# A change to a kernel

A Trainium2 kernel in Tile for eight cores. Each change is traced through the code before it is run; then its result is given, and at the end why.

## The inputs

From the reference program:

~~~python
D_MODEL = 1024
BATCH = 1
SEQ = 512
DEPTH = 1
D_MIX = D_MODEL
N_DN_HEADS = 4
DN_HEAD_DIM = 128
D_DN = N_DN_HEADS * DN_HEAD_DIM
CONV_K = 4
CHUNK = 64
POOL_WINDOWS = (2, 4, 8, 16)
N_POOL_GROUPS = len(POOL_WINDOWS)
D_POOL = D_MIX - D_DN
POOL_GROUP_DIM = D_POOL // N_POOL_GROUPS
D_IN_PROJ = 4 * D_DN + 2 * N_DN_HEADS + D_POOL
SPLITS = (3 * D_DN, 4 * D_DN, 4 * D_DN + N_DN_HEADS, 4 * D_DN + 2 * N_DN_HEADS)
N_EXPERTS = 32
TOP_K = 4
D_EXPERT = D_MODEL
SWIGLU_LIMIT = 7.0
SWIGLU_ALPHA = 1.702
MOE_BLOCK = 256
RMS_EPS = 1e-6
L2_EPS = 1e-6
kernel_name = 'hybrid_deltanet_pool_moe_block'
_drawn_inputs = setup_float32
def setup_float32(seed: int = 0) -> dict:
    key = jax.random.key(0)
    ks = jax.random.split(key, 18)
    L = DEPTH
    f32 = jnp.float32
    def nrm(k, shape, scale):
        return jax.random.normal(k, shape, f32) * scale
    x = nrm(ks[0], (BATCH, SEQ, D_MODEL), 1.0)
    attn_norm_w = 1.0 + nrm(ks[1], (L, D_MODEL), 0.02)
    w_in = nrm(ks[2], (L, D_MODEL, D_IN_PROJ), D_MODEL ** -0.5)
    conv_w = nrm(ks[3], (L, CONV_K, 3 * D_DN), CONV_K ** -0.5)
    a_log = jnp.log(jax.random.uniform(ks[4], (L, N_DN_HEADS), f32, 1.0, 16.0))
    dt = jnp.exp(jax.random.uniform(ks[5], (L, N_DN_HEADS), f32, math.log(1e-3), math.log(1e-1)))
    dt_bias = dt + jnp.log(-jnp.expm1(-dt))
    dn_norm_w = 1.0 + nrm(ks[6], (L, DN_HEAD_DIM), 0.02)
    pool_w = nrm(ks[7], (L, N_POOL_GROUPS, POOL_GROUP_DIM, POOL_GROUP_DIM), POOL_GROUP_DIM ** -0.5)
    pool_scale = 1.0 + nrm(ks[8], (L, D_POOL), 0.1)
    w_out = nrm(ks[9], (L, D_MIX, D_MODEL), D_MIX ** -0.5)
    ffn_norm_w = 1.0 + nrm(ks[10], (L, D_MODEL), 0.02)
    w_router = nrm(ks[11], (L, D_MODEL, N_EXPERTS), D_MODEL ** -0.5)
    b_router = nrm(ks[12], (L, N_EXPERTS), 0.01)
    w_gate_up = nrm(ks[13], (L, N_EXPERTS, D_MODEL, 2 * D_EXPERT), D_MODEL ** -0.5)
    b_gate_up = nrm(ks[14], (L, N_EXPERTS, 2 * D_EXPERT), 0.01)
    w_down = nrm(ks[15], (L, N_EXPERTS, D_EXPERT, D_MODEL), D_EXPERT ** -0.5)
    b_down = nrm(ks[16], (L, N_EXPERTS, D_MODEL), 0.01)
    final_norm_w = 1.0 + nrm(ks[17], (D_MODEL,), 0.02)
    return {'x': x, 'attn_norm_w': attn_norm_w, 'w_in': w_in, 'conv_w': conv_w,
            'a_log': a_log, 'dt_bias': dt_bias, 'dn_norm_w': dn_norm_w,
            'pool_w': pool_w, 'pool_scale': pool_scale, 'w_out': w_out,
            'ffn_norm_w': ffn_norm_w, 'w_router': w_router, 'b_router': b_router,
            'w_gate_up': w_gate_up, 'b_gate_up': b_gate_up, 'w_down': w_down,
            'b_down': b_down, 'final_norm_w': final_norm_w}
def setup_float32(seed=0):
    import zlib
    import numpy as np
    out = dict(_drawn_inputs(seed))
    spreads = {}
    factors = {'b_gate_up': 8.0, 'b_down': 8.0, 'final_norm_w': 2.871}
    for name, (base, spread) in spreads.items():
        noise = np.random.default_rng([zlib.crc32(name.encode()), seed]).standard_normal(out[name].shape)
        drawn = base * np.exp(spread * noise) if base else spread * noise
        out[name] = __import__('jax').numpy.asarray(drawn.astype(out[name].dtype))
    for name, factor in factors.items():
        out[name] = (out[name] * factor).astype(out[name].dtype)
    return out
def setup_inputs():
    return {k: jnp.asarray(v).astype(jnp.bfloat16) for k, v in setup_float32(0).items()}
~~~

## The kernel

This version passes the check below. Parts that the changes do not touch are left out, as marked.

~~~python
import numpy as np
import concourse.bass as bass
from concourse import masks, mybir
F32 = mybir.dt.float32
F16 = mybir.dt.float16
BF = mybir.dt.bfloat16
I32 = mybir.dt.int32
AF = mybir.ActivationFunctionType
ALU = mybir.AluOpType
ALL = ("core_a", "core_b", "hbm")
CAP = 128
NEG = -1.0e30
# ... lines 13 to 39 left out
def kernel(tc, ins, outs):
    nc = tc.nc
    G8 = [list(range(8))]
# ... lines 43 to 47 left out
    es = ExitStack()
    with es:
        es.enter_context(tc.manual_schedule())
        sb = es.enter_context(tc.sbuf_pool(name="sb", bufs=1))
        ps = es.enter_context(tc.psum_pool(name="ps", bufs=8))
        cur = [0]
        total = 196 * 1024
        def at(shape, dt, name, offset):
            return sb.tile(shape, dt, name=name, offset=offset)
        K = 1024
# ... lines 58 to 80 left out
        def psum(shape, dt=F32, name="pt"):
            return ps.tile(shape, dt, name=name, tag="ps")
# ... lines 83 to 86 left out
        ident, tri_lt, bigM, bigQ, iota1, ones16 = (cd[:, i, :] for i in range(6))
# ... lines 88 to 109 left out
        x1 = keep([64, 1024], F32, "x1")
# ... lines 111 to 114 left out
        idb = keep([128, 128], BF, "idb")
# ... lines 116 to 153 left out
        def ld(out, in_, after=None):
# ... lines 155 to 163 left out
        def load_gu(e, part=range(16), after=None):
# ... lines 165 to 170 left out
        dn = [None] * 4
        def load_dn(e, part=range(8), after=None):
            if dn[e] is None:
                dn[e] = at([128, 8, 1024], BF, f"dn{e}", OFF_DN[e % 2])
            for q in part:
                ld(dn[e][:, q, :], dnw[0, e, q * 128:(q + 1) * 128, :], after)
                after = None
        def load_dn3():
            dn[3] = at([128, 8, 1024], BF, "dn3", OFF_DN[1])
            for q in range(4):
                c = slice(q * 256, (q + 1) * 256)
                ld(dn[3][:, :, c], dnw[0, 3, :, c].rearrange("(k p) c -> p k c", p=128))
# ... lines 183 to 217 left out
        def heat(n, width=512):
            pw = psum([128, 512], F32, "heat")
# ... lines 220 to 225 left out
        id32 = keep([64, 64], F32, "id32")
        id16 = dnp([128, 128], F16, "id16")
        nc.vector.tensor_copy(id16[:], idb[:])
        nc.vector.tensor_copy(id32[:], idb[0:64, 0:64])
# ... lines 230 to 236 left out
        pts = [pt2[k // 2][:, k % 2] for k in range(8)]
# ... lines 238 to 249 left out
        def tr(f):
            for k in range(8):
                nc.tensor.transpose(pts[k][:, f, :], xt[:, f, k * 128:(k + 1) * 128], idb[:])
        def hev(k, eng):
            src = pts[k].rearrange("p a b -> p (a b)")
            if eng == "v":
                nc.vector.tensor_scalar(out=hT[:, k, :], in0=src, scalar1=aT[:, k:k + 1], scalar2=None, op0=ALU.mult)
            else:
                nc.scalar.activation(hT[:, k, :], src, AF.Copy, scale=aT[:, k:k + 1])
        def split(dst, src):
            nc.vector.tensor_copy(dst[:, 0, :], src)
            nc.vector.tensor_tensor(out=dst[:, 1, :], in0=src, in1=dst[:, 0, :], op=ALU.subtract)
# ... lines 262 to 267 left out
        nc.tensor.transpose(pa[:], vecA[:], idb[0:8, 0:8])
# ... lines 269 to 272 left out
        nc.scalar.activation(rx[:], ss[:, 0:4], AF.Ln, scale=1.0 / 1024, bias=cb[:, 0:1])
        nc.scalar.activation(rx[:], rx[:], AF.Exp, scale=-0.5)
# ... lines 275 to 287 left out
        def inproj(n, pt, ks):
            for k in ks:
# ... lines 290 to 301 left out
        def silu_act(n, pc, steps=range(3)):
            w = sg32[n]
            if 0 in steps:
                nc.scalar.activation(w[:], pc[:], AF.Exp, scale=-1.0)
            if 1 in steps:
                nc.scalar.activation(w[:], w[:], AF.Ln, bias=cb[:, 1:2])
            if 2 in steps:
                nc.scalar.activation(w[:], w[:], AF.Exp, scale=-1.0)
# ... lines 310 to 318 left out
        def l2_act(n, pq):
            nc.scalar.activation(sg32[n][:], pq[:], AF.Ln, bias=cb[:, 0:1])
            nc.scalar.activation(rt[n][:], sg32[n][:], AF.Exp, scale=-0.5, bias=cb[:, 2:3] if n == "q" else cb[:, 3:4])
# ... lines 322 to 325 left out
        nc.tensor.transpose(pv[:], vec[:], idb[0:12, 0:12])
# ... lines 327 to 333 left out
        nc.scalar.activation(rxrow[:], pRx[:], AF.Copy)
# ... lines 335 to 352 left out
        nc.vector.tensor_copy(ba[:, :, 0:1], bar[:, :, bass.ds(hsel, 1)])
        nc.vector.tensor_scalar(out=sv(4), in0=bar[:, :, bass.ds(hsel + 4, 1)].rearrange("p a b -> p (a b)"),
                                scalar1=scf[:, 1:2], scalar2=None, op0=ALU.add)
# ... lines 356 to 360 left out
        nc.vector.scalar_tensor_tensor(out=sv(4), in0=sv(4), scalar=0.0, in1=sv(3), op0=ALU.max, op1=ALU.add)
# ... lines 362 to 369 left out
        nc.vector.tensor_tensor(out=nlb, in0=nlb, in1=sv(0), op=ALU.add)
# ... lines 371 to 377 left out
        def rowsum(dst, big, cr=range(4)):
            for c in cr:
                if big is not None:
                    nc.tensor.matmul(C(dst, c), lhsT=ident, rhs=big, start=True, stop=False)
                for a in range(2):
                    nc.tensor.matmul(C(dst, c), lhsT=gbc[:, 4 * a + c, :], rhs=tri_le, start=(big is None and a == 0),
# ... lines 384 to 388 left out
        nc.vector.tensor_tensor(out=sv(11), in0=gcum, in1=nlb, op=ALU.subtract)
        nc.vector.tensor_tensor(out=sv(7), in0=gtot, in1=gcum, op=ALU.subtract)
# ... lines 391 to 402 left out
        def decay_rows(i):
            for c in range(2 * i, 2 * i + 2):
                nc.scalar.activation(D[:, c, :], C(pM, c), AF.Exp, scale=-1.0, bias=s4[:, 11, c:c + 1])
# ... lines 406 to 415 left out
        nc.scalar.activation(sv(13), nlb, AF.Exp, scale=-1.0)
# ... lines 417 to 433 left out
        def evac(i, dst, src):
            if i == 0:
                nc.vector.tensor_copy(dst, src)
            else:
                nc.scalar.activation(dst, src, AF.Copy)
        def mm(i, pairs, name, n=128):
            pt = psum([128, 2, n], F32, name)
            for j in range(2):
                for a, (l, r) in enumerate(pairs):
                    nc.tensor.matmul(pt[:, j, :], lhsT=ident if l is None else l[:, j, :],
                                     rhs=ident if r is None else r[:, j, :], start=(a == 0), stop=(a == len(pairs) - 1))
# ... lines 445 to 451 left out
        for i in range(2):
            for j in range(2):
                nc.tensor.transpose(pt8[i][:, j, :], M8[i][:, j, :], ident)
# ... lines 455 to 459 left out
        for i in range(2):
            nc.gpsimd.tensor_tensor(out=IB8[i][:], in0=B8[i][:], in1=bc2(ident), op=ALU.add)
# ... lines 462 to 487 left out
        for c in range(4):
            nc.tensor.transpose(ptk[:, c, :], C(kn, c), ident)
# ... lines 490 to 510 left out
        for c in range(4):
            nc.scalar.activation(kd[:, c, :], ptk[:, c, :], AF.Copy, scale=s4[:, 9, c:c + 1])
# ... lines 513 to 515 left out
        for i, w in enumerate((1, 2, 4, 8)):
            t = dnp([128, 528], F16, f"pw{i}")
# ... lines 518 to 520 left out
            nc.gpsimd.tensor_tensor(out=t[:, 16:528], in0=a[:, 16:528], in1=a[:, 16 - w:528 - w], op=ALU.add)
# ... lines 522 to 543 left out
        first = True
        for i in range(2):
            pt = psum([128, 2, 128], F32, "pw")
            for j in range(2):
                c = 2 * i + j
                nc.tensor.matmul(pU[:, c, :], lhsT=NN[i][:, j, :], rhs=X3[i][:, j, 128:192], start=first, stop=False,
                                 skip_group_check=True)
                first = False
                nc.tensor.matmul(pU[:, c, :], lhsT=ident, rhs=X1[i][:, j, 128:192], start=False, stop=True,
                                 skip_group_check=True)
            for j in range(2):
                nc.tensor.matmul(pt[:, j, :], lhsT=X3[i][:, j, 0:128], rhs=NN[i][:, j, :], start=True, stop=False)
                nc.tensor.matmul(pt[:, j, :], lhsT=X1[i][:, j, 0:128], rhs=ident, start=False, stop=True)
            wT[i] = dnp([128, 2, 128], F16, f"wT{i}")
            nc.scalar.activation(wT[i][:], pt[:], AF.Copy)
        mixT = at([128, 512], F16, "mixT", 128 * K)
        pw2 = psum([128, 9], BF, "pw2")
        nc.tensor.transpose(pw2[:], vecB[:], idb[0:9, 0:9])
# ... lines 562 to 564 left out
        nc.tensor.transpose(pb[:], bgr[:], idb[0:64, 0:64])
        nc.vector.tensor_copy(bgT[:], pb[:])
        nc.gpsimd.tensor_scalar(out=bgT1[:], in0=bgT[:], scalar1=1.0, scalar2=None, op0=ALU.add)
        nc.gpsimd.tensor_tensor(out=wrf[:], in0=wr[:], in1=fT[:].unsqueeze(2).to_broadcast([128, 8, 32]), op=ALU.mult)
        mr = at([128, 8, 64], F16, "mr", 131 * K)
        sr = at([64, 8, 64], F32, "sr", 132 * K)
        es1 = ExitStack()
        cc = es1.enter_context(tc.collective(replica_groups=G8, shared_outs=[mr[:], sr[:]], sems=1))
# ... lines 573 to 575 left out
        ssb = at([64, 512], F32, "ssb", 129 * K)
        S = None
        def tail(c, vn, S):
            oc = slice(c * 128, (c + 1) * 128)
            if c > 0:
                nc.tensor.matmul(pO[:, oc], lhsT=S[:], rhs=C(qe, c), start=False, stop=False, skip_group_check=True)
            nc.tensor.matmul(pO[:, oc], lhsT=vn[:], rhs=C(QK, c), start=(c == 0), stop=True, skip_group_check=True)
            nc.scalar.activation(osq[:, oc], pO[:, oc], AF.Square)
            last = nc.vector.scalar_tensor_tensor(out=mixT[0:64, oc], in0=pO[:, oc], scalar=dT[0:64, 0:1], in1=s2["v"][0:64, oc],
                                           op0=ALU.mult, op1=ALU.mult)
            nc.tensor.matmul(pss[:, oc], lhsT=onesb[0:64, 0:64], rhs=osq[:, oc], start=True, stop=True)
            nc.scalar.activation(ssb[:, oc], pss[:, oc], AF.Copy)
            return last
# ... lines 589 to 595 left out
        for c in range(4):
            i, j = divmod(c, 2)
            if c > 0:
                nc.tensor.matmul(pU[:, c, :], lhsT=wT[i][:, j, :], rhs=S[:], start=False, stop=True, skip_group_check=True)
            vn = dnp([128, 64], F16, f"vn{c}")
            nc.vector.tensor_copy(vn[:], pU[:, c, :])
            Sc = S
            if c < 3:
                pS = psum([128, 64], F32, "pS")
                nc.tensor.matmul(pS[:], lhsT=kd[:, c, :], rhs=vn[:], start=True, stop=True)
                S = dnp([128, 64], F16, f"S{c}")
                if c == 0:
                    nc.vector.tensor_copy(S[:], pS[:])
                else:
                    nc.vector.scalar_tensor_tensor(out=S[:], in0=Sc[:], scalar=gt[:, c:c + 1], in1=pS[:],
                                                   op0=ALU.mult, op1=ALU.add)
            if c == 0:
                pool_mm(2)
            last = tail(c, vn, Sc)
            if c == 0:
                pool_mm(3)
                nc.scalar.activation(mixT[64:128, :], pY[64:128, :], AF.Copy, scale=dT[64:128, 0:1])
        heat(6)
        load_dn(0)
        load_wo()
        load_gu(1, range(10))
        load_gu(1, range(10, 16), after=last)
        tl = Alloc((134 * K, 140 * K), (128 * K, 131 * K))
        with es1:
            n = cc.remote_dma_broadcast_einops(mr[:], mixT[:].rearrange("p (s f) -> p s f", s=8),
                                               remote_sem=cc.sems[0], rearrange="R P S F -> S P R F")
            n += cc.remote_dma_broadcast_einops(sr[:], ssb[:].rearrange("p (s f) -> p s f", s=8),
                                                remote_sem=cc.sems[0], rearrange="R P S F -> S P R F")
            cc.wait_inc(cc.sems[0], n, acquire=[mr[:], sr[:]])
        pw = psum([64, 512], F32, "heat")
        nc.tensor.matmul(pw[:], lhsT=id32[:], rhs=sr[:].rearrange("p s f -> p (s f)"), start=True, stop=True)
# ... lines 632 to 634 left out
        nc.vector.tensor_tensor(out=sh[:], in0=sr5[:, :, 0, :], in1=sr5[:, :, 1, :], op=ALU.add)
        nc.scalar.activation(sh[:], sh[:], AF.Ln, scale=1.0 / 128, bias=cb[0:64, 0:1])
        nc.scalar.activation(shh[:], sh[:], AF.Exp, scale=-0.5)
# ... lines 638 to 640 left out
        hall_ = mo([128, 2, 4, 512], BF, "hall")
        hall = [hall_[:, hf] for hf in range(2)]
        gall = mo([128, 4, 40], F16, "gall")
        AGP = "R (f p) d -> S (R p) f d"
        es2 = ExitStack()
        cc = es2.enter_context(tc.collective(replica_groups=G8, shared_outs=[hall_[:], gall[:]], sems=3))
        H = lambda t, hf: t[:, hf * 512:(hf + 1) * 512]
# ... lines 648 to 652 left out
        for hf in range(2):
            po = psum([64, 512])
            for R in range(8):
                nc.tensor.matmul(po[:], lhsT=mr[:, R, :], rhs=H(wo[:, R], hf), start=(R == 0), stop=(R == 7))
            nc.vector.tensor_tensor(out=H(x1, hf), in0=po[:], in1=H(xr, hf), op=ALU.add)
            if hf == 0:
                half_done = nc.vector.tensor_tensor(out=x1b[0][:], in0=H(x1, 0), in1=H(fwr, 0), op=ALU.mult)
                nc.scalar.activation(H(junk, 0), H(x1, 0), AF.Square, accum_out=st[:, 0:1])
        pl = psum([64, 32])
        px = [psum([128, 4, 64], F32, f"px{hf}") for hf in range(2)]
        for hf in range(2):
            for k in range(4):
                kk = hf * 4 + k
                nc.tensor.transpose(px[hf][:, k, :], x1[:, kk * 128:(kk + 1) * 128], id32[:])
        nc.scalar.activation(x1T[0][:], px[0][:], AF.Copy)
        nc.vector.tensor_copy(x1T[1][:], px[1][:])
        nc.scalar.activation(H(junk, 1), H(x1, 1), AF.Square, accum_out=st[:, 5:6])
        nc.vector.tensor_tensor(out=st[:, 0:1], in0=st[:, 0:1], in1=st[:, 5:6], op=ALU.add)
        nc.scalar.activation(st[:, 1:2], st[:, 0:1], AF.Ln, scale=1.0 / 1024, bias=cb[0:64, 0:1])
        nc.scalar.activation(st[:, 1:2], st[:, 1:2], AF.Exp, scale=-0.5)
        for k in range(8):
            nc.tensor.matmul(pl[:], lhsT=x1T[k // 4][:, k % 4, :], rhs=wrf[:, k, :], start=(k == 0), stop=(k == 7))
        rows_done = nc.vector.tensor_tensor(out=x1b[1][:], in0=H(x1, 1), in1=H(fwr, 1), op=ALU.mult)
# ... lines 676 to 679 left out
        nc.vector.scalar_tensor_tensor(out=Lx[:, 0:32], in0=pl[:], scalar=st[:, 1:2], in1=br[:], op0=ALU.mult, op1=ALU.add)
# ... lines 681 to 697 left out
        load_dn(1, range(4))
        load_dn(1, range(4, 6), after=half_done)
        load_dn(1, range(6, 7), after=rows_done)
        load_dn(1, range(7, 8), after=gates_done)
# ... lines 702 to 704 left out
        with es2:
            nh = [cc.remote_dma_broadcast_einops(hall[hf], x1b[hf][:], remote_sem=cc.sems[hf], repeat=AGP,
                                                 sizes={"f": 4, "p": 16}) for hf in range(2)]
            ng = cc.remote_dma_broadcast_einops(gall[:], gs16[:], remote_sem=cc.sems[2], repeat=AGP, sizes={"f": 4, "p": 16})
            cc.wait_inc(cc.sems[0], nh[0], acquire=[hall[0]])
            cc.wait_inc(cc.sems[1], nh[1], acquire=[hall[1]])
            cc.wait_inc(cc.sems[2], ng, acquire=[gall[:]])
# ... lines 712 to 715 left out
        nc.vector.tensor_scalar(out=msk, in0=gall[:, :, bass.ds(pid_v * 4, 4)], scalar1=0.0, scalar2=None, op0=ALU.is_gt)
# ... lines 717 to 727 left out
        cmax = mo([1, 1], I32, "cmax")
        nc.vector.tensor_scalar(out=cnt[:], in0=pc[0:1, :], scalar1=1.0, scalar2=float(CAP), op0=ALU.max, op1=ALU.min)
        nc.vector.tensor_reduce(out=cmax[:], in_=pc[0:1, :], axis=mybir.AxisListType.X, op=ALU.max)
        posm = mo([128, 4, 4], F32, "posm")
        nc.vector.scalar_tensor_tensor(out=posm[:], in0=pp_[:], scalar=1.0, in1=msk, op0=ALU.add, op1=ALU.mult)
        ET = mybir.EngineType
        P = [mo([128, 4, CAP], BF, f"P{e}") for e in range(4)]
        def build_p(e):
            for f in range(4):
                nc.vector.tensor_scalar(out=P[e][:, f, :], in0=iota1[:, 0:CAP], scalar1=posm[:, f, e:e + 1],
                                        scalar2=rs[:, f:f + 1], op0=ALU.is_equal, op1=ALU.mult)
        build_p(0)
        build_p(1)
        PE, VE, AE = nc.tensor, nc.vector, nc.scalar
        def load_count(e):
            v = nc.values_load(cnt[0:1, e:e + 1], engines=(ET.PE, ET.DVE, ET.Activation), min_val=1, max_val=CAP,
                               skip_runtime_bounds_check_because="clamped by the instruction that writes it")
            PE.move_shape([PE.shape_register(e)], [[(1, v)]])
            for eng in (VE, AE):
                eng.move_shape([eng.shape_register(e), eng.shape_register(4 + e)], [[(1, v)], [(1, v), (CAP, 4)]])
        cols = lambda ap, eng, e: ap.shape_from_register(eng.shape_register(e))
        cols4 = lambda ap, eng, e: ap.shape_from_register(eng.shape_register(4 + e))
        XT = [mo([128, 8, CAP], BF, f"XT{e}") for e in range(4)]
        XT_off = mo.p - 8 * K
        def dispatch(e):
            for h in range(2):
                pt = psum([128, 4, CAP], F32, "pd")
                for k in range(4):
                    for f in range(4):
                        nc.tensor.matmul(cols(pt[:, k, :], PE, e), lhsT=hall[h][:, f, k * 128:(k + 1) * 128],
                                         rhs=cols(P[e][:, f, :], PE, e), start=(f == 0), stop=(f == 3))
                if h == 0:
                    nc.scalar.activation(cols4(XT[e][:, 0:4, :], AE, e), cols4(pt[:], AE, e), AF.Copy)
                else:
                    nc.vector.tensor_copy(cols4(XT[e][:, 4:8, :], VE, e), cols4(pt[:], VE, e))
        gl2 = mo([128, 4, 4, 2], F16, "gl2")
        nc.gpsimd.memset(gl2[:], 1.0)
        gsl = mo([CAP, 4], F32, "gsl")
        Wc = mo([CAP, 4, 512], F16, "Wc")
        def slot_gates():
            pgs = psum([CAP, 4, 2])
            for e in range(4):
                for f in range(4):
                    nc.tensor.matmul(pgs[:, e, :], lhsT=P[e][:, f, :], rhs=gl2[:, f, e, :], start=(f == 0), stop=(f == 3))
            nc.vector.tensor_scalar(out=gsl[:], in0=pgs[:, :, 1], scalar1=1.0e-30, scalar2=None, op0=ALU.max)
            nc.vector.reciprocal(gsl[:], gsl[:])
            nc.vector.tensor_tensor(out=gsl[:], in0=gsl[:], in1=pgs[:, :, 0], op=ALU.mult)
        def slot_tokens(e):
            pw = psum([CAP, 512], BF)
            for f in range(4):
                nc.tensor.transpose(pw[:, f * 128:(f + 1) * 128], P[e][:, f, :], idb[:])
            nc.vector.tensor_scalar(out=Wc[:, e, :], in0=pw[:], scalar1=0.0, scalar2=None, op0=ALU.is_gt)
        y = at([CAP, 4, 1024], F16, "y", 24 * K)
        act = [mo([128, 8, CAP], BF, f"act{i}") for i in range(2)]
        gt_ = mo([128, 8, CAP], F16, "gate")
        ut_ = mo([128, 8, CAP], F16, "up")
        nc.gpsimd.memset(gt_[:], 0.0)
        nc.gpsimd.memset(ut_[:], 0.0)
        def gate_up(e, between=None):
            a = act[e % 2]
            q4 = lambda t, hf: t[:, hf * 4:hf * 4 + 4, :]
            for part, dst in ((0, gt_), (1, ut_)):
                for hf in range(2):
                    pt = psum([128, 4, CAP], F32, "pgu")
                    for t in range(4):
                        ft = part * 8 + hf * 4 + t
                        for k in range(8):
                            nc.tensor.matmul(cols(pt[:, t, :], PE, e), lhsT=gu[e][:, k, ft * 128:(ft + 1) * 128],
                                             rhs=cols(XT[e][:, k, :], PE, e), start=(k == 0), stop=(k == 7))
                    for t in range(4):
                        b = e * 16 + part * 8 + hf * 4 + t
                        if part == 0:
                            nc.vector.tensor_scalar(out=cols(dst[:, hf * 4 + t, :], VE, e), in0=cols(pt[:, t, :], VE, e),
                                                    scalar1=bgT[:, b:b + 1], scalar2=7.0, op0=ALU.add, op1=ALU.min)
                        else:
                            nc.scalar.activation(cols(dst[:, hf * 4 + t, :], AE, e), cols(pt[:, t, :], AE, e), AF.Identity,
                                                 bias=bgT1[:, b:b + 1])
                    if part == 0 and hf == 0 and between is not None:
                        between()
                    if part == 0:
                        nc.scalar.activation(q4(a, hf), q4(gt_, hf), AF.Sigmoid, scale=1.702)
                    if part == 0 and hf == 1:
                        for h in range(2):
                            nc.vector.tensor_tensor(out=q4(gt_, h), in0=q4(gt_, h), in1=q4(a, h), op=ALU.mult)
                    if part == 1:
                        nc.vector.tensor_scalar(out=cols4(q4(ut_, hf), VE, e), in0=cols4(q4(ut_, hf), VE, e), scalar1=-6.0, scalar2=8.0,
# ... lines 814 to 831 stand in the diff
                for t in range(4):
                    nc.tensor.transpose(pw[:, t, :], yT[e % 2][h][:, t, :], ident)
                src = pw[:].rearrange("p a b -> p (a b)")
                if h == 0:
                    nc.scalar.activation(H(y[:, e], h), src, AF.Copy, scale=gsl[:, e:e + 1])
                else:
                    nc.vector.tensor_scalar(out=H(y[:, e], h), in0=src, scalar1=gsl[:, e:e + 1], scalar2=None, op0=ALU.mult)
        load_count(0)
        dispatch(0)
        load_count(1)
        build_p(2)
        build_p(3)
        nc.vector.tensor_copy(gl2[:, :, :, 0], gall[:, :, bass.ds(pid_v * 4, 4)])
        dispatch(1)
        load_count(2)
        load_count(3)
        gate_up(0)
        dispatch(2)
        dispatch(3)
        for i in range(2):
# ... lines 852 to 866 stand in the diff
            A = Alloc((48 * K, 64 * K))
            pe = A([128, 4], F32, "pe")
            ge = A([128, 4, 2], F16, "ge")
            be = A([128, 16], F32, "be")
            ber = A([128, 1], F32, "ber")
            gx = A([CAP, 1], F32, "gx")
            Px = A([128, 4, CAP], BF, "Px")
            XTx = A([128, 8, CAP], BF, "XTx")
            hx = A([128, 16, CAP], F16, "hx")
            gx_, ux_ = hx[:, 0:8, :], hx[:, 8:16, :]
            ax = A([128, 8, CAP], BF, "ax")
            yx = A([CAP, 1024], F16, "yx")
# ... lines 879 to 884 stand in the diff
                                        op0=ALU.add)
            with tc.For_i(0, 4 * passes, hint_engines=()) as i:
                e = i % 4
                one = bass.ds(e, 1)
                for q in range(8):
                    r = slice(q * 128, (q + 1) * 128)
                    nc.gpsimd.dma_start(out=gux[:, q, :], in_=guw[0, one, r, :].rearrange("o p c -> p (o c)"))
                    nc.gpsimd.dma_start(out=dnx[:, q, :], in_=dnw[0, one, r, :].rearrange("o p c -> p (o c)"))
                nc.vector.tensor_copy(pe[:], posx[:, :, bass.ds(i, 1)].rearrange("p f o -> p (f o)"))
                nc.vector.tensor_copy(ge[:], gl2[:, :, one, :].rearrange("p f o t -> p (f o) t"))
                nc.vector.tensor_copy(be[:, 0:8], bgT[:, bass.ds(e * 16, 8)])
                nc.vector.tensor_copy(be[:, 8:16], bgT1[:, bass.ds(e * 16 + 8, 8)])
                for f in range(4):
# ... lines 898 to 924 stand in the diff
                nc.vector.tensor_tensor(out=gx_, in0=gx_, in1=ax[:], op=ALU.mult)
# ... lines 926 to 972 stand in the diff
                dt = h * 4 + t
                for k in range(8):
                    nc.tensor.matmul(cols(pt[:, t, :], PE, 3), lhsT=dn[3][:, k, dt * 128:(dt + 1) * 128],
                                     rhs=cols(act[1][:, k, :], PE, 3), start=(k == 0), stop=(k == 7))
            if h == 0:
# ... lines 978 to 990 stand in the diff
        fw = fin([128, 512], BF, "fw")
        for hf in range(2):
            nc.sync.dma_start(out=fw[64 * hf:64 * hf + 64, :],
                              in_=ins["final_norm_w"][hf * 512:(hf + 1) * 512].unsqueeze(0).to_broadcast([64, 512]))
        pairs = fin([128, 128], F32, "pairs")
        for a in range(2):
            for b in range(2):
                nc.gpsimd.tensor_copy(pairs[64 * a:64 * a + 64, 64 * b:64 * b + 64], cd[64 * a:64 * a + 64, 0, 64 * a:64 * a + 64])
# ... lines 999 to 1021 stand in the diff
                cc.wait_inc(cc.sems[i], ns[i], acquire=[rc[i // 2][i % 2][:]])
        pf = [psum([128, 512], F32, f"pf{hf}") for hf in range(2)]
# ... lines 1024 to 1032 stand in the diff
        jk = fin([128, 512], F16, "jk")
        sq2 = fin([128, 2], F32, "sq2")
        yo = [fin([128, 256], BF, f"yo{c}") for c in range(2)]
        yall = [at([128, 8, 256], BF, f"yall{c}", 32 * K + 4 * K * c) for c in range(2)]
        for hf in range(2):
            r = slice(64 * hf, 64 * hf + 64)
            nc.scalar.activation(jk[r], half(hf), AF.Square, accum_out=sq2[r, 0:1])
            nc.vector.tensor_tensor(out=xf[r], in0=half(hf), in1=fw[r], op=ALU.mult)
        pn = psum([128, 1], F32, "pn")
        nc.tensor.matmul(pn[:], lhsT=pairs[:], rhs=sq2[:, 0:1], start=True, stop=True)
        nc.scalar.activation(sq2[:, 1:2], pn[:], AF.Ln, scale=1.0 / 1024, bias=cb[:, 0:1])
# ... lines 1044 to 1054 stand in the diff
                (nc.sync if hf == 0 else nc.scalar).dma_start(
                    out=outs[0][0][:, o:o + 256].rearrange("(r p) f -> p r f", r=8), in_=yall[c][64 * hf:64 * hf + 64])
~~~

## The check

Each version is built for the chip and then run in the instruction-level simulator with its race detector on. The run must end, and the outputs must be finite and agree with the reference within bounds. A version can fail by a data race, a semaphore race, a deadlock, NaN or inf, wrong values, a read of memory that it has not written, or a refusal by the build. The simulator fills memory that was never written with NaN and refuses most reads of bytes that still belong to an earlier tile. Tile gives a tile its slot at its first write; tiles of one tag take their slots in the order in which the code first writes them, while other ready work may be reordered; a deadlock over slots is found when the kernel is built.

## Change 1, to the kernel above

~~~diff
--- before.py
+++ after.py
@@ -814,18 +814,20 @@
                                                 op0=ALU.max, op1=ALU.min)
                         nc.vector.tensor_tensor(out=q4(a, hf), in0=q4(gt_, hf), in1=q4(ut_, hf), op=ALU.mult)
         yT = [[at([128, 4, CAP], F16, f"yT{i}{h}", XT_off + i * 2 * K + h * K) for h in range(2)] for i in range(2)]
-        def down(e):
-            pts = [psum([128, 4, CAP], F32, "pdn") for h in range(2)]
-            for ks in (range(4), range(4, 8)):
-                for h in range(2):
-                    for t in range(4):
-                        dt = h * 4 + t
-                        for k in ks:
-                            nc.tensor.matmul(cols(pts[h][:, t, :], PE, e), lhsT=dn[e][:, k, dt * 128:(dt + 1) * 128],
-                                             rhs=cols(act[e % 2][:, k, :], PE, e), start=(k == 0 and t == 0), stop=(k == 7),
-                                             skip_group_check=True)
-            nc.scalar.activation(cols4(yT[e % 2][0][:], AE, e), cols4(pts[0][:], AE, e), AF.Copy)
-            nc.vector.tensor_copy(cols4(yT[e % 2][1][:], VE, e), cols4(pts[1][:], VE, e))
+        def down(e, part=None):
+            for h in range(2):
+                pt = psum([128, 4, CAP], F32, "pdn")
+                for t in range(4):
+                    dt = h * 4 + t
+                    for k in range(8):
+                        nc.tensor.matmul(cols(pt[:, t, :], PE, e), lhsT=dn[e][:, k, dt * 128:(dt + 1) * 128],
+                                         rhs=cols(act[e % 2][:, k, :], PE, e), start=(k == 0), stop=(k == 7))
+                if part is not None and h == 0:
+                    part()
+                if h == 0:
+                    nc.scalar.activation(cols4(yT[e % 2][0][:], AE, e), cols4(pt[:], AE, e), AF.Copy)
+                else:
+                    nc.vector.tensor_copy(cols4(yT[e % 2][1][:], VE, e), cols4(pt[:], VE, e))
         def turn(e, hs=range(2)):
             for h in hs:
                 pw = psum([CAP, 4, 128], F16, "pyt")
@@ -852,15 +854,11 @@
             for h in range(2):
                 nc.gpsimd.memset(yT[i][h][:], 0.0)
         slot_gates()
-        gate_up(1)
-        for e in range(4):
-            slot_tokens(e)
-        down(0)
-        load_dn(2)
-        gate_up(2, lambda: turn(0))
-        down(1)
-        load_dn3()
-        turn(1)
+        snd, rc = ([[at([128, 2, 512], F16, f"{n}{hf}{fp}", o + 2 * K * (2 * hf + fp)) for fp in range(2)] for hf in range(2)]
+                   for n, o in (("snd", 0), ("rc", 8 * K)))
+        acc_ = at([128, 4, 1024], F16, "acc", 16 * K)
+        acc = [acc_[:, f, :] for f in range(4)]
+        nc.gpsimd.memset(acc_[:], 0.0)
         def overflow():
             gux = at([128, 8, 2048], BF, "gux", 64 * K)
             dnx = at([128, 8, 1024], BF, "dnx", 32 * K)
@@ -879,6 +877,7 @@
             Wx = A([CAP, 512], F16, "Wx")
             passes = -(-512 // CAP) - 1
             posx = A([128, 4, 4 * passes], F32, "posx")
+            px, pw = psum([128, 512], F32, "px"), psum([CAP, 512], BF, "pxw")
             flat = lambda ap: ap.rearrange("p o c -> p (o c)")
             for i in range(passes):
                 nc.vector.tensor_scalar(out=posx[:, :, 4 * i:4 * i + 4], in0=posm[:], scalar1=-float((i + 1) * CAP), scalar2=None,
@@ -898,27 +897,26 @@
                     nc.vector.tensor_scalar(out=Px[:, f, :], in0=iota1[:, 0:CAP], scalar1=pe[:, f:f + 1],
                                             scalar2=rs[:, f:f + 1], op0=ALU.is_equal, op1=ALU.mult)
                 with tc.For_i(0, 8, hint_engines=()) as k:
-                    pt = psum([128, CAP], F32, "px")
+                    pt = px[:, 0:CAP]
                     for f in range(4):
-                        nc.tensor.matmul(pt[:], lhsT=hall_[:, bass.ds(k // 4, 1), f, bass.ds((k % 4) * 128, 128)]
+                        nc.tensor.matmul(pt, lhsT=hall_[:, bass.ds(k // 4, 1), f, bass.ds((k % 4) * 128, 128)]
                                          .rearrange("p o c -> p (o c)"), rhs=Px[:, f, :], start=(f == 0), stop=(f == 3))
-                    nc.vector.tensor_copy(flat(XTx[:, bass.ds(k, 1), :]), pt[:])
-                pgs = psum([CAP, 2], F32, "px")
-                pw = psum([CAP, 512], BF, "px")
+                    nc.vector.tensor_copy(flat(XTx[:, bass.ds(k, 1), :]), pt)
+                pgs = px[0:CAP, 0:2]
                 for f in range(4):
-                    nc.tensor.matmul(pgs[:], lhsT=Px[:, f, :], rhs=ge[:, f, :], start=(f == 0), stop=(f == 3))
+                    nc.tensor.matmul(pgs, lhsT=Px[:, f, :], rhs=ge[:, f, :], start=(f == 0), stop=(f == 3))
                     nc.tensor.transpose(pw[:, f * 128:(f + 1) * 128], Px[:, f, :], idb[:])
                 nc.vector.tensor_scalar(out=gx[:], in0=pgs[:, 1:2], scalar1=1.0e-30, scalar2=None, op0=ALU.max)
                 nc.vector.reciprocal(gx[:], gx[:])
                 nc.vector.tensor_tensor(out=gx[:], in0=gx[:], in1=pgs[:, 0:1], op=ALU.mult)
                 nc.vector.tensor_scalar(out=Wx[:], in0=pw[:], scalar1=0.0, scalar2=None, op0=ALU.is_gt)
                 with tc.For_i(0, 16, hint_engines=()) as t:
-                    pt = psum([128, CAP], F32, "px")
+                    pt = px[:, 0:CAP]
                     for k in range(8):
-                        nc.tensor.matmul(pt[:], lhsT=gux[:, k, bass.ds(t * 128, 128)], rhs=XTx[:, k, :],
+                        nc.tensor.matmul(pt, lhsT=gux[:, k, bass.ds(t * 128, 128)], rhs=XTx[:, k, :],
                                          start=(k == 0), stop=(k == 7))
                     nc.vector.tensor_copy(ber[:], be[:, bass.ds(t, 1)])
-                    nc.vector.tensor_scalar(out=flat(hx[:, bass.ds(t, 1), :]), in0=pt[:], scalar1=ber[:, 0:1],
+                    nc.vector.tensor_scalar(out=flat(hx[:, bass.ds(t, 1), :]), in0=pt, scalar1=ber[:, 0:1],
                                             scalar2=None, op0=ALU.add)
                 nc.vector.tensor_scalar(out=gx_, in0=gx_, scalar1=7.0, scalar2=None, op0=ALU.min)
                 nc.scalar.activation(ax[:], gx_, AF.Sigmoid, scale=1.702)
@@ -926,47 +924,48 @@
                 nc.vector.tensor_scalar(out=ux_, in0=ux_, scalar1=-6.0, scalar2=8.0, op0=ALU.max, op1=ALU.min)
                 nc.vector.tensor_tensor(out=ax[:], in0=gx_, in1=ux_, op=ALU.mult)
                 for hf in range(2):
-                    pt = psum([CAP, 512], F32, "px")
+                    pt = px[0:CAP]
                     for k in range(8):
-                        nc.tensor.matmul(pt[:], lhsT=ax[:, k, :], rhs=H(dnx[:, k], hf), start=(k == 0), stop=(k == 7))
-                    nc.scalar.activation(H(yx, hf), pt[:], AF.Copy, scale=gx[:, 0:1])
+                        nc.tensor.matmul(pt, lhsT=ax[:, k, :], rhs=H(dnx[:, k], hf), start=(k == 0), stop=(k == 7))
+                    nc.scalar.activation(H(yx, hf), pt, AF.Copy, scale=gx[:, 0:1])
                 for f in range(4):
                     for hf in range(2):
-                        pt = psum([128, 512], F32, "px")
-                        nc.tensor.matmul(pt[:], lhsT=Wx[:, f * 128:(f + 1) * 128], rhs=H(yx, hf), start=True, stop=True)
-                        nc.vector.tensor_tensor(out=H(acc[f], hf), in0=pt[:], in1=H(acc[f], hf), op=ALU.add)
-        snd, rc = ([[at([128, 2, 512], F16, f"{n}{hf}{fp}", o + 2 * K * (2 * hf + fp)) for fp in range(2)] for hf in range(2)]
-                   for n, o in (("snd", 0), ("rc", 8 * K)))
-        acc_ = at([128, 4, 1024], F16, "acc", 16 * K)
-        acc = [acc_[:, f, :] for f in range(4)]
-        def combine01():
-            for f in range(4):
-                for hf in range(2):
-                    pt = psum([128, 512], F32, "pcb")
-                    for e in range(2):
-                        nc.tensor.matmul(pt[:], lhsT=Wc[:, e, f * 128:(f + 1) * 128], rhs=H(y[:, e], hf),
-                                         start=(e == 0), stop=(e == 1))
-                    if hf == 1:
-                        nc.scalar.activation(H(acc[f], hf), pt[:], AF.Copy)
+                        nc.tensor.matmul(px[:], lhsT=Wx[:, f * 128:(f + 1) * 128], rhs=H(yx, hf), start=True, stop=True)
+                        nc.vector.tensor_tensor(out=H(acc[f], hf), in0=px[:], in1=H(acc[f], hf), op=ALU.add)
+        def check_overflow():
+            many = nc.values_load(cmax[0:1, 0:1], min_val=0, max_val=512,
+                                  skip_runtime_bounds_check_because="a count of tokens")
+            with tc.If(many > CAP, preferred_fallthrough_block=False):
+                overflow()
+        gate_up(1)
+        for e in range(4):
+            slot_tokens(e)
+        down(0)
+        load_dn(2)
+        gate_up(2, lambda: turn(0))
+        down(1, check_overflow)
+        load_dn3()
+        gate_up(3, lambda: turn(1))
+        down(2)
+        held = [[None] * 4 for _ in range(2)]
+        by_pe = ((3,), (1, 3))
+        def combine(es, hf, fs=range(4)):
+            for f in fs:
+                first, last, pe = es[0] == 0, es[-1] == 3, f in by_pe[hf]
+                if first:
+                    held[hf][f] = psum([128, 512], F32, "pcb")
+                pt = held[hf][f]
+                if first and pe:
+                    nc.tensor.matmul(pt[:], lhsT=ident, rhs=H(acc[f], hf), start=True, stop=False, skip_group_check=True)
+                for e in es:
+                    nc.tensor.matmul(pt[:], lhsT=Wc[:, e, f * 128:(f + 1) * 128], rhs=H(y[:, e], hf),
+                                     start=(e == 0 and not pe), stop=(e == 3), skip_group_check=True)
+                if last:
+                    d = snd[hf][f // 2][:, f % 2, :]
+                    if pe:
+                        nc.scalar.activation(d, pt[:], AF.Copy)
                     else:
-                        nc.vector.tensor_copy(H(acc[f], hf), pt[:])
-        held = [[None] * 4 for _ in range(2)]
-        def combine2(hf):
-            for f in range(4):
-                pt = held[hf][f] = psum([128, 512], F32, "pcb")
-                if f % 2 == 1:
-                    nc.tensor.matmul(pt[:], lhsT=ident, rhs=H(acc[f], hf), start=True, stop=False, skip_group_check=True)
-                nc.tensor.matmul(pt[:], lhsT=Wc[:, 2, f * 128:(f + 1) * 128], rhs=H(y[:, 2], hf),
-                                 start=(f % 2 == 0), stop=False, skip_group_check=True)
-        def combine3(hf):
-            for f in range(4):
-                pt, d = held[hf][f], snd[hf][f // 2][:, f % 2, :]
-                nc.tensor.matmul(pt[:], lhsT=Wc[:, 3, f * 128:(f + 1) * 128], rhs=H(y[:, 3], hf), start=False, stop=True,
-                                 skip_group_check=True)
-                if f % 2 == 0:
-                    nc.vector.tensor_tensor(out=d, in0=pt[:], in1=H(acc[f], hf), op=ALU.add)
-                else:
-                    nc.scalar.activation(d, pt[:], AF.Copy)
+                        nc.vector.tensor_tensor(out=d, in0=pt[:], in1=H(acc[f], hf), op=ALU.add)
         def down3(h):
             pt = psum([128, 4, CAP], F32, "pdn")
             for t in range(4):
@@ -978,13 +977,6 @@
                 nc.scalar.activation(cols4(yT[1][0][:], AE, 3), cols4(pt[:], AE, 3), AF.Copy)
             else:
                 nc.vector.tensor_copy(cols4(yT[1][1][:], VE, 3), cols4(pt[:], VE, 3))
-        combine01()
-        gate_up(3)
-        down(2)
-        many = nc.values_load(cmax[0:1, 0:1], min_val=0, max_val=512,
-                              skip_runtime_bounds_check_because="a count of tokens")
-        with tc.If(many > CAP, preferred_fallthrough_block=False):
-            overflow()
         fin = Alloc((40 * K, 64 * K))
         bd = fin([32, 1024], BF, "bd")
         nc.sync.dma_start(out=bd[:], in_=ins["b_down"][0])
@@ -999,23 +991,28 @@
         pgt = psum([32, 64])
         nc.tensor.transpose(pgt[:], gat[:], id32[:])
         gT = fin([32, 64], F16, "gT")
+        x1s = fin([64, 2, 1024], BF, "x1s")
+        nc.gpsimd.tensor_copy(x1s[:, 0, :], x1[:])
+        nc.gpsimd.tensor_tensor(out=x1s[:, 1, :], in0=x1[:], in1=x1s[:, 0, :], op=ALU.subtract)
         nc.vector.tensor_copy(gT[:], pgt[:])
         es3 = ExitStack()
         cc = es3.enter_context(tc.collective(replica_groups=G8, shared_outs=[r[:] for h in rc for r in h], sems=4))
+        combine([0, 1], 0)
         turn(2)
         with es3:
             def send(hf):
                 return [cc.remote_dma_broadcast_einops(rc[hf][fp][:], snd[hf][fp][:], remote_sem=cc.sems[2 * hf + fp],
                                                        rearrange="R (S p) f d -> S (R p) f d") for fp in range(2)]
             down3(0)
-            combine2(0)
+            combine([2], 0)
             turn(3, [0])
+            combine([0, 1, 2], 1, [0, 1])
             down3(1)
-            combine3(0)
+            combine([3], 0)
             ns = send(0)
             turn(3, [1])
-            combine2(1)
-            combine3(1)
+            combine([0, 1, 2], 1, [2, 3])
+            combine([3], 1)
             ns += send(1)
             nc.scalar.preload_act_table_set(ACTSET)
             for i in range(4):
@@ -1024,9 +1021,8 @@
         half = lambda hf: pf[hf][64 * hf:64 * hf + 64, :]
         for hf in range(2):
             nc.tensor.matmul(half(hf), lhsT=gT[:], rhs=H(bd, hf), start=True, stop=False)
-        for hf in range(2):
-            nc.tensor.matmul(half(hf), lhsT=id32[:], rhs=H(x1, hf), start=False, stop=False)
-        for hf in range(2):
+            for i in range(2):
+                nc.tensor.matmul(half(hf), lhsT=idb[0:64, 0:64], rhs=x1s[:, i, hf * 512:hf * 512 + 512], start=False, stop=False)
             for f in range(4):
                 nc.tensor.matmul(half(hf), lhsT=bsum[:, f, :], rhs=rc[hf][f // 2][:, f % 2, :], start=False, stop=(f == 3))
         xf = fin([128, 512], F32, "xf")
@@ -1044,11 +1040,13 @@
         nc.scalar.activation(sq2[:, 1:2], sq2[:, 1:2], AF.Exp, scale=-0.5)
         nc.vector.tensor_scalar(out=yo[0][:], in0=xf[:, 0:256], scalar1=sq2[:, 1:2], scalar2=None, op0=ALU.mult)
         nc.scalar.activation(yo[1][:], xf[:, 256:512], AF.Copy, scale=sq2[:, 1:2])
-        with tc.collective(replica_groups=G8, shared_outs=[yall[0][:], yall[1][:]], sems=2) as cc:
-            ns = [cc.remote_dma_broadcast_einops(yall[c][:], yo[c][:], remote_sem=cc.sems[c], repeat="R p f -> S p R f")
-                  for c in range(2)]
+        with tc.collective(replica_groups=G8, shared_outs=[yall[0][:], yall[1][:]], sems=4) as cc:
+            ns = [cc.remote_dma_broadcast_einops(yall[c][64 * hf:64 * hf + 64], yo[c][64 * hf:64 * hf + 64],
+                                                 remote_sem=cc.sems[2 * c + hf], repeat="R p f -> S p R f")
+                  for c in range(2) for hf in range(2)]
             for c in range(2):
-                cc.wait_inc(cc.sems[c], ns[c], acquire=[yall[c][:]])
+                for hf in range(2):
+                    cc.wait_inc(cc.sems[2 * c + hf], ns[2 * c + hf], acquire=[yall[c][64 * hf:64 * hf + 64]])
         for c in range(2):
             for hf in range(2):
                 o = hf * 512 + c * 256
~~~

### Trace

1. The hunks in order.
- `down`: one PSUM tile per half, inner loop over all eight `k`, optional `part()` between the first half's matmuls and its copy.
- After `slot_gates()`: `snd`, `rc`, `acc_` are named earlier, and a GpSimd `memset` clears `acc_`. `gate_up(1)` through `turn(1)` move down.
- `overflow`: two PSUM tiles, `px` and `pw`, replace the per-use tiles.
- `check_overflow` is called from `down(1, ...)`; `gate_up(3)` and `down(2)` move up, with `turn(1)` inside `gate_up(3)`.
- `combine(es, hf, fs)` replaces `combine01`, `combine2` and `combine3`.
- `x1s`: a BF pair standing for `x1`, fed to the PE through `idb`.
- Last collective: four half broadcasts on four semaphores.

2. `down` start flags. `pt` is [128,4,128] F32, 2048 B, one bank. At t=0, k=0 starts and k=1..7 accumulate; at t=1, k=0 starts again and clears the bank's bits. Does that hurt t=0? Its group ended at k=7 and gets no more matmuls, and per the Trainium skill (PSUM) a start clears bits, never data. At t=3 the same holds. The copy reads all four blocks at `v` columns each, exactly those written.

3. Addresses. `snd`: four tiles of 2·512·2 = 2048 B, 0 to 8K. `rc`: 8K to 16K. `acc_`: 4·1024·2 = 8 KiB, 16K to 24K. `y`: 24K to 32K. No overlap among them. The new early write is the `memset` of 16K..24K. `gate_up(0)` stands before it, so a first gate/up weight tile in those bytes would already have had its readers issued, and the tile release orders the memset behind them. The offsets inside `load_gu` are left out.

4. Who writes `acc` before its reads? Formerly `combine01` filled it; now the memset does, all four `f` and both halves. Readers are `overflow` (a DVE add in place) and `combine`. With no overflow, `acc` is zero, and the y0 and y1 terms now come from PSUM. The sum is unchanged.

5. `check_overflow` inside `down(1)`. `cmax` was written before `posm`, far earlier. At the `If`, one PSUM tile of `down` is live and `overflow` adds two: three of eight. The build must also accept the branch's tiles: `gux` 64K..96K (8·2048·2 = 32 KiB), `dnx` 32K..48K, `A` 48K..64K. Formerly only `dn[3]` was still to be read; now `gu[3]`, `dn[2]` and the second half of `dn[1]` are also live. Do those lie under 32K..96K? Already consumed are `gu[0]`, `gu[1]` and `gu[2]` (`gate_up(2)` precedes `down(1)`). Two 32 KiB slots there belonging to `gu[1]` and `gu[2]` would fit, but the constants for `OFF_DN` and `gu` are left out. No printed line shows a clash; this remains the least visible point.

6. `overflow` on one `px`. The k-loop writes `px[:, 0:128]` over f=0..3 and DVE copies it; the next trip's start=True write must wait for that copy, and the back edge is a barrier. `pgs = px[0:CAP, 0:2]` accumulates over f while the transposes go to `pw`, another bank, so its bits survive. Then 16 trips, two full-width outputs and eight adds, each written then read. `pw` is [128,512] BF, 1024 B. PE writes and DVE/ACT reads of the shared bank are serialized within one tensor. All operands keep their shapes. With 512 tokens and four of 32 experts, the mean count is 64, so the branch is probably not taken.

7. Buffer reuse after the reorder. `act[1]`: written by `gate_up(1)`, read by `down(1)`, rewritten by `gate_up(3)` afterwards. `yT[1]`: `down(1)`, then `turn(1)` inside `gate_up(3)`, then `down3`. `yT[0]`: `down(0)`, `turn(0)` inside `gate_up(2)`, then `down(2)`, `turn(2)`. Each write comes after the previous reader.

8. `combine` by hand. `combine([0,1], 0)`: f=0 starts at e=0; f=3 is by PE, starts with `ident` times `acc`, so e=0 has start False. `[2]` on half 0 follows `turn(2)`; `[3]` follows `turn(3,[0])`. Half 1: `[0,1,2]` over f 0,1 then 2,3, and `[3]` after `turn(3,[1])`. Every `held` entry exists before use, each has its own bank, and `stop` falls at e=3. `snd` gets f=0..3 in both halves before its send.

9. PSUM slots. Half 0 holds 4; `turn(2)` and `down3(0)` use transients; `turn(3,[0])` one more; then f 0,1 of half 1 makes 6 held; `down3(1)` makes 7. `combine([3],0)` frees 4, then two more are held: 4 plus one `pyt`. Would strict rotation by eight lock? Counting from `held[0][0]` as 0: 1,2,3 held, 4,5 `turn(2)`, 6 `down3(0)`, 7 `turn(3,[0])`, 8 is `held[1][0]`, needing slot 0, which is freed only later. But slots come from a free pool, not by rotation, so slots released by the `turn` and `down3` copies serve. Those copies on ACT and DVE wait on PE work already issued, so no cycle forms.

10. `x1s`: [64,2,1024] BF, 4096 B in the 24 KiB of `fin`. Visible tiles: `bd` 2048, `x1s` 4096, `fw` 1024, `pairs` 512, `jk` 1024, `yo` 1024, and `xf` at 2048 if it is 512 F32 wide: 11776 B, with over 12 KiB left. GpSimd reads and writes only SBUF here. The high part plus remainder carries about 16 mantissa bits, far finer than the BF output. `idb[0:64,0:64]` with BF rhs is a legal pair. Each half group starts with `gT`·`bd` and stops at f=3; the halves use different tiles and partitions.

11. Remote sends. `ns` in `send` order matches `rc[i // 2][i % 2]` with semaphore i. The last collective: index 2c+hf in both list and wait; source [64,256], destination [64,8,256] on the same 64 partitions, matching `"R p f -> S p R f"`. Each semaphore has one broadcast, so no increment can satisfy another wait. The four acquires cover both halves of both `yall`, before the output DMAs.

12. Weighing. No fault follows from the printed lines. The riskiest new access is the earlier `overflow` placing `gux` and `dnx` while `gu[3]` and `dn[2]` live; `gate_up(2)` standing before `down(1, check_overflow)` closes it for the consumed weights, with the offsets unseen. Next is the held-bank count, closed by `combine([3], 0)` releasing four at a peak of 7. The forecast is a pass.

Verdict before the run: it passes the check (chance of passing: 80 in 100).

### Result

The version passed the check.

## Why change 1 passed

A near version deadlocked:

~~~text
concourse.bass_interp.DeadlockException: Deadlock detected!
Tile px_2071 (needed by I-2015, BassTileConditionalBlock from kernel.py::939) is waiting for a slot of tag 'ps' of pool 'ps' (bufs=8); only 1 of that tag's slots is held (by pdn_1975), but this control-flow block can't start until as many are free as its body uses.
If the tiles on a line above must be live at the same time, raise bufs= for their tag or give some of them another tag.
Core 0, ins I-2158, InstActivation from kernel.py::828 deadlocked waiting for instruction I-2015, BassTileConditionalBlock from kernel.py::939 to start in instruction I-2158
[cut]
~~~

From that version to this one:

~~~diff
--- before.py
+++ after.py
@@ -878,4 +878,5 @@
             passes = -(-512 // CAP) - 1
             posx = A([128, 4, 4 * passes], F32, "posx")
+            px, pw = psum([128, 512], F32, "px"), psum([CAP, 512], BF, "pxw")
             flat = lambda ap: ap.rearrange("p o c -> p (o c)")
             for i in range(passes):
@@ -897,13 +898,12 @@
                                             scalar2=rs[:, f:f + 1], op0=ALU.is_equal, op1=ALU.mult)
                 with tc.For_i(0, 8, hint_engines=()) as k:
-                    pt = psum([128, CAP], F32, "px")
+                    pt = px[:, 0:CAP]
                     for f in range(4):
-                        nc.tensor.matmul(pt[:], lhsT=hall_[:, bass.ds(k // 4, 1), f, bass.ds((k % 4) * 128, 128)]
+                        nc.tensor.matmul(pt, lhsT=hall_[:, bass.ds(k // 4, 1), f, bass.ds((k % 4) * 128, 128)]
                                          .rearrange("p o c -> p (o c)"), rhs=Px[:, f, :], start=(f == 0), stop=(f == 3))
-                    nc.vector.tensor_copy(flat(XTx[:, bass.ds(k, 1), :]), pt[:])
-                pgs = psum([CAP, 2], F32, "px")
-                pw = psum([CAP, 512], BF, "px")
+                    nc.vector.tensor_copy(flat(XTx[:, bass.ds(k, 1), :]), pt)
+                pgs = px[0:CAP, 0:2]
                 for f in range(4):
-                    nc.tensor.matmul(pgs[:], lhsT=Px[:, f, :], rhs=ge[:, f, :], start=(f == 0), stop=(f == 3))
+                    nc.tensor.matmul(pgs, lhsT=Px[:, f, :], rhs=ge[:, f, :], start=(f == 0), stop=(f == 3))
                     nc.tensor.transpose(pw[:, f * 128:(f + 1) * 128], Px[:, f, :], idb[:])
                 nc.vector.tensor_scalar(out=gx[:], in0=pgs[:, 1:2], scalar1=1.0e-30, scalar2=None, op0=ALU.max)
@@ -912,10 +912,10 @@
                 nc.vector.tensor_scalar(out=Wx[:], in0=pw[:], scalar1=0.0, scalar2=None, op0=ALU.is_gt)
                 with tc.For_i(0, 16, hint_engines=()) as t:
-                    pt = psum([128, CAP], F32, "px")
+                    pt = px[:, 0:CAP]
                     for k in range(8):
-                        nc.tensor.matmul(pt[:], lhsT=gux[:, k, bass.ds(t * 128, 128)], rhs=XTx[:, k, :],
+                        nc.tensor.matmul(pt, lhsT=gux[:, k, bass.ds(t * 128, 128)], rhs=XTx[:, k, :],
                                          start=(k == 0), stop=(k == 7))
                     nc.vector.tensor_copy(ber[:], be[:, bass.ds(t, 1)])
-                    nc.vector.tensor_scalar(out=flat(hx[:, bass.ds(t, 1), :]), in0=pt[:], scalar1=ber[:, 0:1],
+                    nc.vector.tensor_scalar(out=flat(hx[:, bass.ds(t, 1), :]), in0=pt, scalar1=ber[:, 0:1],
                                             scalar2=None, op0=ALU.add)
                 nc.vector.tensor_scalar(out=gx_, in0=gx_, scalar1=7.0, scalar2=None, op0=ALU.min)
@@ -925,13 +925,12 @@
                 nc.vector.tensor_tensor(out=ax[:], in0=gx_, in1=ux_, op=ALU.mult)
                 for hf in range(2):
-                    pt = psum([CAP, 512], F32, "px")
+                    pt = px[0:CAP]
                     for k in range(8):
-                        nc.tensor.matmul(pt[:], lhsT=ax[:, k, :], rhs=H(dnx[:, k], hf), start=(k == 0), stop=(k == 7))
-                    nc.scalar.activation(H(yx, hf), pt[:], AF.Copy, scale=gx[:, 0:1])
+                        nc.tensor.matmul(pt, lhsT=ax[:, k, :], rhs=H(dnx[:, k], hf), start=(k == 0), stop=(k == 7))
+                    nc.scalar.activation(H(yx, hf), pt, AF.Copy, scale=gx[:, 0:1])
                 for f in range(4):
                     for hf in range(2):
-                        pt = psum([128, 512], F32, "px")
-                        nc.tensor.matmul(pt[:], lhsT=Wx[:, f * 128:(f + 1) * 128], rhs=H(yx, hf), start=True, stop=True)
-                        nc.vector.tensor_tensor(out=H(acc[f], hf), in0=pt[:], in1=H(acc[f], hf), op=ALU.add)
+                        nc.tensor.matmul(px[:], lhsT=Wx[:, f * 128:(f + 1) * 128], rhs=H(yx, hf), start=True, stop=True)
+                        nc.vector.tensor_tensor(out=H(acc[f], hf), in0=px[:], in1=H(acc[f], hf), op=ALU.add)
         def check_overflow():
             many = nc.values_load(cmax[0:1, 0:1], min_val=0, max_val=512,
~~~

The likeliest place to break is `down(1, check_overflow)`. `part()` runs after the first half's matmuls and before `nc.scalar.activation(cols4(yT[e % 2][0][:], AE, e), cols4(pt[:], AE, e), AF.Copy)`. So a `pdn` tile is live when the conditional block must start, and the copy that frees it comes later in the code.

The deciding rule comes from the message: a control-flow block "can't start until as many are free as its body uses". In the near version the body wrote a fresh `psum(...)` tile at each use: one in the k loop, `pgs`, `pw`, one in the t loop, two for `hf`, eight in the f/hf loops, 14 in all for a tag with `bufs=8`. The message does not print the number demanded, but seven free slots were too few, so the block wanted all eight. One slot was held by `pdn_1975`. Block I-2015 waited for that slot, while I-2158, the activation at line 828, which by the diff's line numbers is the quoted copy, waited for I-2015 to start. The cycle closed.

Here `px, pw = psum([128, 512], F32, "px"), psum([CAP, 512], BF, "pxw")` cuts the body to two tiles, and every later use is a slice of `px` or `pw`. One held plus two needed fits eight. The near version was stopped by a deadlock report; whether the overflow branch executes in the passing run is not shown.

On a chip. No chip run of this version is shown, and a pass in the simulator leaves that open.

The trace in hindsight. The forecast was right. Step 5 decided it, with "three of eight": one `pdn` plus `px` and `pw`, which recounts correctly. It treated the two tiles as additions at the `If` and did not say that the block reserves its body's slots before it starts, nor that the held tile's copy follows the block.

Step 10 is false in its list of "Visible tiles": 11776 B omits `gT` (128 B) and `sq2` (8 B); the true sum is 11912 B of 24576, so "over 12 KiB left" still holds.

Step 12 ranked the placing of `gux` and `dnx` first and left the block's own slots out of its list; the near run broke on slots of tag `ps`.

The pass settles step 9's slot count. Steps 3 and 5 rested on left-out weight offsets.

To carry over. When a conditional block is moved between a PSUM tile's matmuls and the copy that frees it, count the slots its body uses under that tag (all of them, if it writes many separate tiles) against the slots left free, since the block needs them before it starts.
